# A change to a kernel

A Trainium2 kernel in Tile. Each change is traced through the code before it is run; then its result is given, and at the end why.

## The inputs

From the reference program:

~~~python
D_MODEL = 1024
BATCH = 1
SEQ = 256
DEPTH = 2
CHUNK = 64
N_A = DEPTH // 2
N_B = DEPTH - N_A
N_DENSE = (DEPTH + 1) // 2
N_MOE = DEPTH // 2
GMLP_CHUNK = 128
A_FFN = 6 * D_MODEL
A_HALF = A_FFN // 2
A_GROUPS = 8
A_GROUP_DIM = A_HALF // A_GROUPS
B_HEAD_DIM = 64
B_HEADS = D_MODEL // B_HEAD_DIM
Q_BLOCK = 128
D_FF = ((8 * D_MODEL // 3 + 255) // 256) * 256
N_EXPERTS = 8
TOP_K = 2
D_EXPERT = 7 * D_MODEL // 2
RMS_EPS = 1e-6
NEG_INF = -1e30
kernel_name = "yoco_gmlp_fox_moe_trunk"
_drawn_inputs = setup_inputs
def setup_inputs(seed: int = 0) -> dict:
    key = jax.random.key(seed)
    ks = jax.random.split(key, 24)
    def dense(k, shape, fan_in, s=1.0):
        return jax.random.normal(k, shape, jnp.float32) * (s * fan_in ** -0.5)
    def gain(k, shape):
        return 1.0 + 0.02 * jax.random.normal(k, shape, jnp.float32)
    return {
        "x": jax.random.normal(ks[0], (BATCH, SEQ, D_MODEL), jnp.float32),
        "a_norm_g": gain(ks[1], (N_A, D_MODEL)),
        "a_w_in": dense(ks[2], (N_A, D_MODEL, A_FFN), D_MODEL),
        "a_v_norm_g": gain(ks[3], (N_A, A_HALF)),
        "a_w_spatial": dense(ks[4], (N_A, A_GROUPS, GMLP_CHUNK, GMLP_CHUNK), GMLP_CHUNK, 0.5),
        "a_b_spatial": 1.0 + 0.1 * jax.random.normal(ks[5], (N_A, A_GROUPS, GMLP_CHUNK), jnp.float32),
        "a_w_out": dense(ks[6], (N_A, A_HALF, D_MODEL), A_HALF),
        "f_norm_g": gain(ks[7], (N_DENSE, D_MODEL)),
        "f_w_in": dense(ks[8], (N_DENSE, D_MODEL, 2 * D_FF), D_MODEL),
        "f_w_out": dense(ks[9], (N_DENSE, D_FF, D_MODEL), D_FF),
        "kv_norm_g": gain(ks[10], (D_MODEL,)),
        "kv_w": dense(ks[11], (D_MODEL, 2 * D_MODEL + B_HEADS), D_MODEL),
        "kv_b_f": 4.0 + 0.1 * jax.random.normal(ks[12], (B_HEADS,), jnp.float32),
        "k_norm_g": gain(ks[13], (B_HEAD_DIM,)),
        "b_norm_g": gain(ks[14], (N_B, D_MODEL)),
        "b_w_in": dense(ks[15], (N_B, D_MODEL, 2 * D_MODEL), D_MODEL),
        "q_norm_g": gain(ks[16], (N_B, B_HEAD_DIM)),
        "b_w_out": dense(ks[17], (N_B, D_MODEL, D_MODEL), D_MODEL),
        "m_norm_g": gain(ks[18], (N_MOE, D_MODEL)),
        "m_w_router": dense(ks[19], (N_MOE, D_MODEL, N_EXPERTS), D_MODEL),
        "m_w_in": dense(ks[20], (N_MOE, N_EXPERTS, D_MODEL, 2 * D_EXPERT), D_MODEL),
        "m_w_out": dense(ks[21], (N_MOE, N_EXPERTS, D_EXPERT, D_MODEL), D_EXPERT),
    }
def setup_inputs(seed=0):
    import zlib
    import numpy as np
    out = dict(_drawn_inputs(seed))
    spreads = {}
    factors = {'a_v_norm_g': 3.438,
     'kv_norm_g': 8.0,
     'kv_b_f': 3.807,
     'k_norm_g': 5.066,
     'b_norm_g': 4.507,
     'q_norm_g': 8.0,
     'm_norm_g': 2.68}
    for name, (base, spread) in spreads.items():
        noise = np.random.default_rng([zlib.crc32(name.encode()), seed]).standard_normal(out[name].shape)
        drawn = base * np.exp(spread * noise) if base else spread * noise
        out[name] = __import__('jax').numpy.asarray(drawn.astype(out[name].dtype))
    for name, factor in factors.items():
        out[name] = (out[name] * factor).astype(out[name].dtype)
    return out
~~~

## The kernel

This version passes the check below. Parts that the changes do not touch are left out, as marked.

~~~python
from contextlib import ExitStack
import numpy as np
import concourse.bacc as bacc
import concourse.bass as bass
import concourse.tile as tile
from concourse import mybir
from concourse._compat import with_exitstack
from concourse.bass_utils import run_bass_kernel_spmd
from concourse.masks import make_identity
F32 = mybir.dt.float32
F32R = mybir.dt.float32r
BF16 = mybir.dt.bfloat16
# ... lines 13 to 16 left out
AX = mybir.AxisListType
P = 128
D = 1024
KT = D // P
T = 256
TT = T // P
A_HALF = 3072
GD = 384
# ... lines 25 to 27 left out
NH = 16
HD = 64
# ... lines 30 to 34 left out
HE = HD + 2
BIG = TT * NH * HE
UNIT = 2048
HALF = 1024
N_BIG = 14
N_PARTS = 6
MAGIC = float(0x5F3759DF)
class Stream:
    def __init__(self, nc, big, parts_pool, units, depth):
        self.nc, self.big, self.pool, self.units = nc, big, parts_pool, units
        self.raw, self.parts = [], []
        self.low = nc.vector
        self.next = self.col = 0
        self.set_depth(depth)
    def set_depth(self, depth):
        self.depth = depth
        self.fill()
    def fill(self):
        while len(self.raw) < self.depth and self.next < len(self.units):
            u = self.units[self.next]
            self.next += 1
            if callable(u):
                u()
                continue
            f = u.shape[1]
            t = self.big.tile([P, BIG], F32, name="w_raw", tag="big")
            self.nc.sync.dma_start(t[:, :f], u)
            self.raw.append((t, f))
    def split(self):
        rest = self.split_high()
        return bool(rest and rest())
    def split_high(self):
        if not self.raw:
            return None
        t, f = self.raw[0]
        n = f if f <= HALF else f // 2
        src = t[:, self.col : self.col + n]
        hi = self.pool.tile([P, HALF], F32R, name="w_hi", tag="hi")
        lo = self.pool.tile([P, HALF], F32R, name="w_lo", tag="lo")
        self.nc.scalar.copy(hi[:, :n], src)
        self.parts.append((hi[:, :n], lo[:, :n]))
        self.col += n
        done = self.col == f
# ... lines 78 to 86 stand in the diff
    def ahead(self, held=0, limit=N_PARTS):
        while len(self.parts) < min(N_PARTS - held, limit) and self.split():
            pass
    def take(self, held=0, limit=N_PARTS):
        self.ahead(held + 1 if self.parts else held, limit)
        return self.parts.pop(0)
    def take_one(self):
# ... lines 94 to 99 stand in the diff
    ctx.enter_context(tc.manual_schedule())
    PS = bass.MemoryType.PSUM
    const = ctx.enter_context(tc.tile_pool(name="const", bufs=1))
    bigp = ctx.enter_context(tc.tile_pool(name="bigp", bufs=N_BIG))
# ... lines 104 to 109 stand in the diff
    ps_acc = ctx.enter_context(tc.tile_pool(name="psacc", bufs=4, space=PS))
    def mm_bank():
        return ps_mm.tile([P, 512], F32, name="mm", tag="mm")
    def aux_bank():
        return ps_aux.tile([P, 512], F32, name="aux", tag="aux")
    def acc_bank():
        return ps_acc.tile([P, 512], F32, name="acc", tag="acc")
    def big(dt, name):
        return bigp.tile([P, BIG], dt, name=name, tag="big")
    def bigT(dt, name):
# ... lines 120 to 122 left out
    def tok(t):
        return slice(t * P, (t + 1) * P)
# ... lines 125 to 128 left out
    side = []
    def pop_side(n=1):
        for _ in range(n):
            if side:
                side.pop(0)()
    gain = {}
    def gain_tile():
        return gains.tile([P, D], F32, name="gain", tag="gain")
# ... lines 137 to 140 left out
    h = const.tile([P, TT, D], F32, name="h")
# ... lines 142 to 147 left out
    pa = ga.enter_context(tc.tile_pool(name="pa", bufs=1))
    pb = ga.enter_context(tc.tile_pool(name="pb", bufs=2))
    def load_group(g):
        def go():
            gvs[g] = pb.tile([P, GD], F32, name="gv", tag="gv", bufs=1)
            nc.sync.dma_start(gvs[g], a["a_gv"][g * GD : (g + 1) * GD].partition_broadcast(P))
            wsps[g] = pb.tile([P, P], F32, name="wsp", tag="wsp", bufs=1)
            nc.sync.dma_start(wsps[g], a["a_sp"][g])
        return go
    units = []
    units += [a["a_in"][8, 0][:, : 2 * GD], a["a_in"][8, 0][:, 2 * GD :]]
    units += [lambda: nc.sync.dma_start(h[:, 1, :], a["x"][P:T, :]), a["a_in"][8, 1]]
    for c in range(9, 16):
        units += [a["a_in"][c, 0], a["a_in"][c, 1]]
    units += [load_group(0)]
    for g in range(NG + 1):
        if g < NG:
            units += [a["a_in"][g, 0], a["a_in"][g, 1]]
            if g == NG - 3:
                units += [lambda: load_gain("f_g")]
        if g > 0:
            units += [a["a_out2"][g - 1], a["a_out1"][g - 1]]
    for c in range(NF + 1):
        if c < NF:
            units += [a["f_in"][c, 0], a["f_in"][c, 1]]
        if c > 0:
            units += [a["f_out"][c - 1]]
    units += [a["kv_in"][c, hf] for c in (0, 1) for hf in (0, 1)]
    units += [a["q_in"][c, hf] for c in (0, 1) for hf in (0, 1)]
    units += [a["kv_in"][2, hf] for hf in (0, 1)]
# ... lines 178 to 194 stand in the diff
    wr = const.tile([P, KT * NE], F32, name="wr")
    wr2 = const.tile([P, KT, 2 * NE], F32R, name="wr2")
    def count_up(shape, pattern, base, step, name):
        t = const.tile(shape, F32, name=name)
        nc.gpsimd.iota(t, pattern, base=base, channel_multiplier=step, allow_small_or_imprecise_dtypes=True)
        return t
    iota_e = count_up([P, NE], [[1, NE]], 0, 0, "iota_e")
    iota_1 = count_up([P, T], [[1, T]], 1, 0, "iota_1")
    number = count_up([P, TT], [[P, TT]], 1, 1, "number")
    strict = const.tile([P, P], BF16, name="strict")
# ... lines 205 to 208 left out
    def router_weights():
        nc.gpsimd.dma_start(wr, a["wr"])
        wr3 = wr.rearrange("p (k n) -> p k n", k=KT)
        nc.scalar.copy(wr2[:, :, :NE], wr3)
        nc.vector.tensor_sub(wr2[:, :, NE:], wr3, wr2[:, :, :NE].bitcast(F32))
    def rsqrt(y, ss, scale, steps=False):
# ... lines 215 to 217 left out
        todo = [
            lambda: nc.vector.tensor_scalar(v, ss, scale, EPS, ALU.mult, ALU.add),
            lambda: nc.vector.tensor_scalar(y.bitcast(I32), v.bitcast(I32), -0.5, MAGIC, ALU.mult, ALU.add),
# ... lines 221 to 224 left out
        def newton(c):
            nc.vector.scalar_tensor_tensor(y[:, c], t[:, c], 1.5, y[:, c], ALU.add, ALU.mult)
        for _ in range(3):
            if n > TT:
                todo += [
                    lambda: nc.vector.tensor_mul(t, y, y),
                    lambda: nc.vector.tensor_mul(t, v, t),
                    lambda: newton(slice(0, n)),
                ]
            else:
                todo += [lambda i=i, f=f: f(slice(i, i + 1)) for f in (square_, newton) for i in range(n)]
# ... lines 236 to 242 left out
    def square(t, room=None):
        sq = xn_tile() if room is None else room
        nc.scalar.activation(sq, h[:, t, :], AF.Square, accum_out=ssh[:, t : t + 1])
    def times_gain(xn, t, b, g):
        cs = slice(b * 512, (b + 1) * 512)
        nc.vector.tensor_mul(xn[:, cs], h[:, t, cs], g[:, cs])
    def xn_tile():
        return xnp.tile([P, D], F32, name="xn", tag="xn")
    def normed(t, r, g):
        xn = xn_tile()
        nc.vector.scalar_tensor_tensor(xn, h[:, t, :], r[:, t : t + 1], g, ALU.mult, ALU.mult)
        return xn
    def to_T_half(xn, t, x, b):
        pt = aux_bank().rearrange("p (k n) -> p k n", k=4)
        for k in range(4):
            nc.tensor.transpose(pt[:, k], xn[:, (4 * b + k) * P : (4 * b + k + 1) * P], ident)
        oh = x[0][:, 4 * b : 4 * b + 4, tok(t)]
        ol = x[1][:, 4 * b : 4 * b + 4, tok(t)]
        nc.scalar.copy(oh, pt)
        nc.vector.tensor_sub(ol, pt, oh.bitcast(F32))
    def to_T(xn, t, x):
        for b in range(2):
            to_T_half(xn, t, x, b)
# ... lines 266 to 271 left out
    def natural(bank, x, n, evac, mid=None):
        ps = [bank() for _ in range(TT)]
        for q in range(4):
# ... lines 275 to 279 left out
            if mid is not None and q == 1:
                mid()
            pop_side()
        ws.ahead(1)
        for t in range(TT):
            evac(t, ps[t][:, :n])
    def some_k(ps, x, n, w, t, k0, k1):
        for k in range(k0, k1):
            if k // 2 == len(w):
                w.append(ws.take_one())
            c = k % 2 * n
            mm3(ps[t][:, :n], at(x, k, t), cols(w[k // 2], c, c + n), k == 0, k == KT - 1)
    def natural_first(bank, x, n, evac, halves):
        ps = [bank() for _ in range(TT)]
# ... lines 294 to 299 left out
        ws.ahead(4)
        some_k(ps, x, n, w, 1, 0, 8)
        ws.ahead(1)
        for t in range(TT):
            evac(t, ps[t][:, :n])
    def last_out(part, w, acc, g, x, also=None):
        xn = [xn_tile() for _ in range(TT)]
        def add(t, b):
            hs = h[:, t, b * 512 : (b + 1) * 512]
            nc.vector.tensor_add(hs, hs, acc[t][b])
            times_gain(xn[t], t, b, g)
        for b in range(2):
            for k in w:
                part(k, w[k], 0, b)
            add(0, b)
        for k in w:
            part(k, w[k], 1, 0)
        to_T(xn[0], 0, x)
        add(1, 0)
        ws.split()
        if also is not None:
            also(xn[0], 0)
        for k in w:
            part(k, w[k], 1, 1)
        add(1, 1)
        return [lambda b=b: to_T_half(xn[1], 1, x, b) for b in range(2)], xn[1]
# ... lines 326 to 330 left out
    nothing = acc_bank()
    nc.vector.memset(zeros, 0.0)
    idle()
    def first_norm(t):
        pts = []
        for b in range(2):
            pts.append(aux_bank().rearrange("p (k n) -> p k n", k=4))
# ... lines 338 to 340 left out
        ks = [slice(4 * b, 4 * b + 4) for b in range(2)]
        def hi(b):
            nc.scalar.copy(x[0][:, ks[b], tok(t)], xg[:, ks[b]])
        def lo(b, eng):
            eng.tensor_sub(x[1][:, ks[b], tok(t)], xg[:, ks[b]], x[0][:, ks[b], tok(t)].bitcast(F32))
        for b in range(2):
            nc.vector.tensor_mul(xg[:, ks[b]], pts[b], g_a[:, ks[b], None].to_broadcast([P, 4, P]))
        hi(0)
        lo(0, nc.vector)
        if t == 0:
            idle()
            ws.split()
# ... lines 353 to 358 stand in the diff
    def vcol(t, c):
        o = ((c % 2) * TT + t) * GD
        return vbig[c // 2][:, o : o + GD]
    ssv = pa.tile([P, TT, NG], F32, name="ssv")
    rstd = None
    def norms():
        nonlocal rstd
        rstd = small.tile([P, TT], F32, name="rstd", tag="rstd")
        rsqrt(rstd, ssh, 1.0 / D)
    def warm(func):
        nc.scalar.activation(spare, spare, func)
    def evac_v(c):
        def go(t, ps):
            nc.scalar.activation(vcol(t, c), ps, AF.Gelu, scale=rstd[:, t : t + 1])
            junk = pb.tile([P, GD], F32, name="junk", tag="junk")
# ... lines 374 to 377 left out
    ps, w = [mm_bank() for _ in range(TT)], []
# ... lines 379 to 390 left out
    warm(AF.Gelu)
    ws.ahead(1)
    for t in range(TT):
        evac_v(0)(t, ps[t][:, :GD])
    for c in range(1, NG):
        natural(mm_bank if c % 2 == 0 else acc_bank, x, GD, evac_v(c))
    ss = pa.tile([P, TT], F32, name="ssum")
    rv = pa.tile([P, TT], F32, name="rv")
    nc.vector.tensor_reduce(ss, ssv, AX.X, ALU.add)
    rsqrt(rv, ss, 1.0 / A_HALF)
    yT = {}
    def out_a(g, k, w, t, bs=(0, 1)):
        for b in bs:
            mm3(acc[t][b], at(yT[g], k, t), cols(w, b * 512, (b + 1) * 512), g == 0 and k == 0, g == NG - 1 and k == 2)
    ready = {}
    def prepare(g):
        if g == NG:
            return
        wsp, gv = wsps.pop(g), gvs.pop(g)
        nc.vector.memset(wsp[64:128, 0:64], 0.0)
        todo = [(wsp, pb.tile([P, P], F32R, name="wsh", tag="wsh"), pb.tile([P, P], F32R, name="wsl", tag="wsl"))]
        v2 = big(F32R, "vs")
        for t in range(TT):
            vn = pb.tile([P, GD], F32, name="vn", tag="junk")
            nc.vector.scalar_tensor_tensor(vn, vcol(t, g), rv[:, t : t + 1], gv, ALU.mult, ALU.mult)
            todo.append((vn, *(v2[:, (2 * t + i) * GD : (2 * t + i + 1) * GD] for i in range(2))))
        for src, hi, _ in todo:
            nc.scalar.copy(hi, src)
        for src, hi, lo in todo:
            nc.vector.tensor_sub(lo, src, hi.bitcast(F32))
# ... lines 421 to 424 left out
    def gated(g):
        ut, sp = [], []
        def evac(t, ps):
            u = pb.tile([P, GD], F32, name="u", tag="u")
            nc.scalar.activation(u, ps, AF.Gelu, scale=rstd[:, t : t + 1])
            ut.append(u)
        natural(mm_bank if g else acc_bank, x, GD, evac)
        wsg, *vs = ready.pop(g)
        for t in range(TT):
            sp.append(aux_bank()[:, :GD])
            mm3(sp[t], wsg, vs[t], True, True)
        for t in range(TT):
            nc.vector.scalar_tensor_tensor(ut[t], sp[t], bs[:, g : g + 1], ut[t], ALU.add, ALU.mult)
        return ut
    def transposed_a(g, ys):
        y2 = big(F32R, "y")[:, : 6 * T].rearrange("p (i k n) -> p i k n", i=2, k=3)
        yT[g] = y2[:, 0], y2[:, 1]
        for t in range(TT):
            pt = aux_bank()[:, : 3 * P].rearrange("p (k n) -> p k n", k=3)
# ... lines 444 to 446 left out
            nc.scalar.copy(oh, pt)
            nc.vector.tensor_sub(ol, pt, oh.bitcast(F32))
    first = gated(0)
    side += [lambda: None, lambda: transposed_a(0, first), lambda: prepare(1)]
    for g in range(1, NG):
        ys = gated(g)
        prepare(g + 1)
        if g == 1:
            acc = [[acc_bank() for _ in range(2)] for _ in range(TT)]
# ... lines 456 to 458 left out
                out_a(g - 1, k, w, t)
            if k == 0:
                transposed_a(g, ys)
    x = pairT("xf")
    w = {k: ws.take(held=k) for k in range(3)}
    ws.ahead(3)
    halves, _ = last_out(lambda k, w, t, b: out_a(NG - 1, k, w, t, (b,)), w, acc, gain["f_g"], x)
    load_gain("kv_g")
    ga.close()
# ... lines 468 to 475 stand in the diff
        return g
    gT = {}
    def out_f(c, k, w, t, bs=(0, 1)):
        for b in bs:
            mm3(acc[t][b], at(gT[c], k, t), cols(w, b * 512, (b + 1) * 512), c == 0 and k == 0, c == NF - 1 and k == 1)
    def transposed_f(c, gs):
        gT[c] = (
            pb.tile([P, 2, T], F32R, name="gh", tag="gh"),
            pb.tile([P, 2, T], F32R, name="gl", tag="gl"),
        )
        pt = aux_bank().rearrange("p (k n) -> p k n", k=2)
        for t in range(TT):
            for k in range(2):
                nc.tensor.transpose(pt[:, k, tok(t)], gs[t][:, k * P : (k + 1) * P], ident)
        nc.scalar.copy(gT[c][0], pt)
        nc.vector.tensor_sub(gT[c][1], pt, gT[c][0].bitcast(F32))
    prev = []
    for c in range(NF):
        cur = []
        def evac(t, ps):
            cur.append(swiglu_gate(pb, ps, rstd[:, t : t + 1]))
        if c == 0:
            warm(AF.Silu)
            natural_first(acc_bank, x, 512, evac, [halves[0], lambda: [halves[1](), square(0), square(1), norms()]])
        else:
            natural(mm_bank, x, 512, evac, lambda: transposed_f(c - 1, prev))
            if c == 1:
                acc = [[acc_bank() for _ in range(2)] for _ in range(TT)]
# ... lines 504 to 509 left out
        prev = cur
        if c == NF - 3:
            ws.set_depth(4)
    w = {k: ws.take(held=k) for k in range(2)}
    ws.ahead(3)
    x = pairT("xkv")
    halves, _ = last_out(lambda k, w, t, b: out_f(NF - 1, k, w, t, (b,)), w, acc, gain["kv_g"], x)
    load_gain("b_g")
    gf.close()
    gb = ExitStack()
    pa = gb.enter_context(tc.tile_pool(name="ba", bufs=1))
    pb = gb.enter_context(tc.tile_pool(name="bb", bufs=2))
    p3 = gb.enter_context(tc.tile_pool(name="bc", bufs=3))
# ... lines 523 to 528 stand in the diff
    nc.gpsimd.dma_start(gq, a["q_g"].partition_broadcast(P))
    nc.gpsimd.dma_start(bf, a["b_f"].partition_broadcast(P))
    u01 = pa.tile([P, TT, T], F32, name="u01")
    nc.gpsimd.memset(u01, 1.0)
    for t in range(TT):
        nc.gpsimd.affine_select(
            u01[:, t, :], u01[:, t, :], [[1, T]], ALU.is_ge, 0.0, base=-t * P, channel_multiplier=-1
        )
    mask = pa.tile([P, 3 * P], F32, name="mask")
    nc.gpsimd.memset(mask, 0.0)
# ... lines 539 to 541 left out
    wfh = pa.tile([P, KT, NH], F32R, name="wfh")
    wfl = pa.tile([P, KT, NH], F32R, name="wfl")
    def into(dst, c, scaled):
        def go(t, ps):
            o = dst(t, c)
            ps = ps.rearrange("p (h d) -> p h d", d=HD)
            if scaled:
                nc.scalar.activation(o, ps, AF.Copy, scale=rstd[:, t : t + 1])
            else:
                nc.scalar.copy(o, ps)
        return go
    def head_norm(x, gain_, name):
        ss = pa.tile([P, TT * NH], F32, name=name + "ss")
        r = pa.tile([P, TT * NH], F32, name=name + "r")
        shape = [P, NH, HD]
        def heads(t):
            return x[:, t, :, 0:HD]
        def squares(t):
            sq = xnp.tile([P, D], F32, name="hsq", tag="xn").rearrange("p (h d) -> p h d", d=HD)
            nc.scalar.activation(sq, heads(t), AF.Square)
            nc.vector.tensor_reduce(ss[:, t * NH : (t + 1) * NH], sq, AX.X, ALU.add)
        def by_rstd(t):
            rt = r[:, t * NH : (t + 1) * NH]
# ... lines 565 to 567 left out
        return (
            [lambda t=t: squares(t) for t in range(TT)]
            + [lambda: rsqrt(r, ss, 1.0 / HD)]
# ... lines 571 to 575 left out
    def part_of(x):
        return lambda t, c: x[:, t, 8 * c : 8 * c + 8, 0:HD]
    def heads_T(x, xT, hd, bank=aux_bank):
        pt = bank().rearrange("p (k n) -> p k n", k=2)
        for k in range(2):
            for t in range(TT):
                nc.tensor.transpose(pt[:HE, k, tok(t)], x[:, t, hd + k, :], ident)
        i = hd % KT
        nc.scalar.copy(xT[hd // KT][:HE, i : i + 2, :], pt[:HE])
# ... lines 585 to 590 left out
    fT = pa.tile([NH, T], F32, name="fT")
    def forget():
        wf3 = wf.rearrange("p (k n) -> p k n", k=KT)
        router_weights()
        nc.scalar.copy(wfh, wf3)
        nc.vector.tensor_sub(wfl, wf3, wfh.bitcast(F32))
        nc.vector.tensor_scalar(gq, gq, -(HD**-0.5), None, op0=ALU.mult)
    def forget_mm():
        pf = aux_bank()[:NH, :T]
# ... lines 600 to 602 left out
    def sm(name):
        return pa.tile([P, TT, NH], F32, name=name)
    z, e1, s1, s2, q1, lf = sm("z"), sm("e1"), sm("s1"), sm("s2"), sm("q1"), sm("lf")
    def forget_z():
        pz = aux_bank()[:, : TT * NH].rearrange("p (t n) -> p t n", t=TT)
        for t in range(TT):
            nc.tensor.transpose(pz[:, t], fT[:, tok(t)], ident[:NH, :NH])
            nc.vector.scalar_tensor_tensor(z[:, t], pz[:, t], rstd[:, t : t + 1], bf, ALU.mult, ALU.add)
        nc.vector.scalar_tensor_tensor(e1, z, -1.0, z, ALU.mult, ALU.max)
        nc.scalar.activation(e1, e1, AF.Exp, scale=-1.0)
    def forget_log():
        nc.vector.tensor_scalar(s1, e1, 2.0, None, op0=ALU.add)
# ... lines 615 to 618 left out
        for n in (13, 11, 9, 7, 5, 3):
            nc.vector.scalar_tensor_tensor(q1, q1, 1.0 / n, s2, ALU.add, ALU.mult)
        nc.vector.scalar_tensor_tensor(q1, q1, 1.0, s1, ALU.add, ALU.mult)
        nc.vector.tensor_scalar(z, z, 0.0, None, op0=ALU.min)
        nc.vector.scalar_tensor_tensor(lf, q1, -2.0, z, ALU.mult, ALU.add)
    def forget_sum():
        pc = aux_bank()[:, : TT * NH].rearrange("p (t n) -> p t n", t=TT)
        nc.tensor.matmul(pc[:, 0], u01[:, 0, 0:P], lf[:, 0], start=True, stop=True)
        for t in range(TT):
            nc.tensor.matmul(pc[:, 1], u01[:, t, P:T], lf[:, t], start=t == 0, stop=t == TT - 1)
        nc.vector.tensor_scalar(qn[:, :, :, HD], pc, -1.0, None, op0=ALU.mult)
        nc.vector.tensor_copy(kn[:, :, :, HD + 1], pc)
    def both(*fs):
        return lambda: [f() for f in fs]
    side += [
# ... lines 634 to 638 left out
    natural(acc_bank, x, 512, into(part_of(kn), 1, True))
    side += head_norm(kn, gk, "k")
    side.insert(2, forget_z)
    side.insert(4, forget_log)
    load_gain("m_g")
    qn = heads("qn")
    nc.gpsimd.memset(qn[:, :, :, HD + 1], 1.0)
    nc.gpsimd.memset(kn[:, :, :, HD], 1.0)
    natural(mm_bank, xb, 512, into(part_of(qn), 0, False))
    side += [forget_sum]
    natural(acc_bank, xb, 512, into(part_of(qn), 1, False))
    ws.set_depth(3)
    kT = [bigT(F32, "kT") for _ in range(2)]
    qpieces = head_norm(qn, gq, "q")
    kpieces = [lambda i=i: heads_T(kn, kT, i) for i in range(0, NH, 2)]
    side += [both(q, *kpieces[i : i + 2]) for q, i in zip(qpieces[:4], range(0, 8, 2))] + qpieces[4:]
    vn = bigN(F32, "vn")
    v_into = [
        into(lambda t, c: vn[:, t, c * 512 : (c + 1) * 512].rearrange("p (h d) -> p h d", d=HD), c, True)
# ... lines 658 to 662 left out
    todo = list(range(0, NH, 2))
    for db in range(KT):
        w = ws.take()
        pg = acc_bank()[:, :T]
# ... lines 667 to 669 left out
        if side:
            pop_side()
        else:
            heads_T(qn, qT, todo.pop(0))
    warm(AF.Exp)
    og = (bigT(F32R, "ogh"), bigT(F32R, "ogl"))
    ws.set_depth(4)
# ... lines 677 to 679 left out
    blocks = ((0, slice(0, P)), (1, slice(P, 3 * P)))
    def scores(hd):
        ps = aux_bank()[:, : 3 * P]
        q, k = (x[hd // KT][:HE, hd % KT] for x in (qT, kT))
        for t, cs in blocks:
            nc.tensor.matmul(ps[:, cs], q[:, tok(t)], k[:, : (t + 1) * P], start=True, stop=True)
        return ps
    def exps(hd, ps):
        pr = ring(hd % 3)
        mx = p3.tile([P, 2], F32, name="mx", tag="mx")
        dn = p3.tile([P, 2], F32, name="dn", tag="dn")
        for t, cs in blocks:
            nc.vector.tensor_tensor_reduce(
                out=pr[:, cs], in0=ps[:, cs], in1=mask[:, cs], scale=1.0, scalar=FAR,
                op0=ALU.add, op1=ALU.min, accum_out=mx[:, t : t + 1],
            )
        for t, cs in blocks:
            nc.scalar.activation(
                pr[:, cs], pr[:, cs], AF.Exp, bias=mx[:, t : t + 1], scale=-1.0, accum_out=dn[:, t : t + 1]
            )
        return pr, dn
    def probs(pr, dn):
        nc.vector.reciprocal(dn, dn)
        for t, cs in blocks:
            nc.vector.tensor_scalar(pr[:, cs], pr[:, cs], dn[:, t : t + 1], None, op0=ALU.mult)
    def probs_T(hd, pr):
        pt = mm_bank()[:, : 3 * P]
        for c in range(3):
            nc.tensor.transpose(pt[:, c * P : (c + 1) * P], pr[:, c * P : (c + 1) * P], ident)
# ... lines 709 to 742 stand in the diff
        for q in range(4):
            w = ws.take()
            for t in range(TT):
                for k2 in range(2):
                    k = 2 * q + k2
                    mm3(ps[t], at(x, k, t), cols(w, k2 * 512, (k2 + 1) * 512), k == 0, k == KT - 1)
                    if k == KT - 1:
                        v_into[1](t, ps[t])
                    yield
    ws.low = nc.gpsimd
    pieces = last_values()
    for st in range(NH - 1):
        attend(st)
        for _ in range(2 if st < 5 else 1):
            next(pieces, None)
        if todo:
            heads_T(qn, qT, todo.pop(0), acc_bank)
    acc = [[acc_bank() for _ in range(2)] for _ in range(TT)]
    def out_b(k, w, t, bs=(0, 1)):
        for b in bs:
            mm3(acc[t][b], at(og, k, t), cols(w, b * 512, (b + 1) * 512), k == 0, k == KT - 1)
    N_LAST = 3
    for k in range(KT - N_LAST):
        if k < 4:
            attend(NH - 1 + k)
        if k == 3:
            ws.low = nc.vector
            ws.set_depth(10)
# ... lines 771 to 774 left out
    ws.ahead(N_LAST)
    xr = pairT("xr")
    xns = {}
    def parts_of(xn, t):
        hi = xnp.tile([P, D], F32R, name="xnh", tag="xn")
        square(t, hi)
        nc.scalar.copy(hi, xn)
        pool, tag = (gains, "gain") if t else (xnp, "xn")
        lo = pool.tile([P, D], F32R, name="xnl", tag=tag)
        nc.vector.tensor_sub(lo, xn, hi.bitcast(F32))
        xns[t] = hi, lo
    _, xn1 = last_out(lambda k, w, t, b: out_b(k, w, t, (b,)), w, acc, gain["m_g"], xr, parts_of)
    gb.close()
# ... lines 788 to 793 stand in the diff
    slot = pa.tile([P, TT, NE], F32, name="slot")
    info = pa.tile([P, TT, NE, 6], F32R, name="info")
    most = pa.tile([P, 1], I32, name="most")
    l2 = pa.tile([P, TT, 2, NE], F32, name="l2")
    lg = pa.tile([P, TT, NE], F32, name="rlg")
    top = pa.tile([P, TT, 8], F32, name="top")
    idx = pa.tile([P, TT, 8], U32, name="idx")
    idf = pa.tile([P, TT, 8], F32, name="idf")
    ex = pa.tile([P, TT], F32, name="ex")
    p1 = pa.tile([P, TT], F32, name="p1")
# ... lines 804 to 809 stand in the diff
    def chunk0(t, k0, k1):
        some_k(ps0, xr, 512, w, t, k0, k1)
    root = rsqrt(rm, ssh, 1.0 / D, steps=True)
    def pop_root(n):
        for _ in range(min(n, len(root))):
            root.pop(0)()
    chunk0(0, 0, 4)
    to_T_half(xn1, 1, xr, 0)
    ws.split()
# ... lines 819 to 822 left out
    pl = aux_bank()[: 2 * NE, :T]
# ... lines 824 to 826 left out
    lT = pb.tile([P, T], F32, name="lT", tag="put")[: 2 * NE]
    nc.vector.tensor_copy(lT, pl)
    pop_root(3)
    chunk0(1, 0, 2)
    pz = aux_bank()[:, : TT * 2 * NE].rearrange("p (t i n) -> p t i n", t=TT, i=2)
# ... lines 832 to 834 left out
    route = [
        lambda: nc.vector.tensor_copy(l2, pz),
        lambda: nc.vector.tensor_add(lg, l2[:, :, 0], l2[:, :, 1]),
        lambda: [nc.vector.max(top[:, t], lg[:, t]) for t in range(TT)],
        lambda: [nc.vector.max_index(idx[:, t], top[:, t], lg[:, t]) for t in range(TT)],
        lambda: nc.vector.tensor_copy(idf, idx),
    ]
    for f in route:
        f()
        pop_root(1)
    for t in range(TT):
# ... lines 846 to 851 stand in the diff
    nc.tensor.matmul(pp[:, 1], ones, chosen[:, 0], start=True, stop=False)
    nc.tensor.matmul(pp[:, 1], strict, chosen[:, 1], start=False, stop=True)
    pn = aux_bank()[:, :NE]
    for t in range(TT):
# ... lines 856 to 861 stand in the diff
            info[:, :, :, 3], rm[:, :, None].to_broadcast([P, TT, NE]), info[:, :, :, 1].bitcast(F32)
        )
        nc.gpsimd.tensor_copy(info[:, :, :, 4], number[:, :, None].to_broadcast([P, TT, NE]))
        nc.gpsimd.tensor_scalar(p1, ex, 1.0, None, op0=ALU.add)
        nc.vector.reciprocal(p1, p1)
        nc.gpsimd.tensor_mul(p2, ex, p1)
        nc.gpsimd.tensor_sub(gate, chosen, o1)
        nc.gpsimd.tensor_mul(gate, gate, p2[:, :, None].to_broadcast([P, TT, NE]))
        nc.gpsimd.tensor_mul(o1, o1, p1[:, :, None].to_broadcast([P, TT, NE]))
        nc.gpsimd.tensor_add(gate, gate, o1)
        nc.gpsimd.tensor_copy(info[:, :, :, 0], gate)
# ... lines 873 to 884 stand in the diff
        def choose(p):
            pick[p] = pb.tile([P, TT, 2, P], F32R, name="pick", tag="pick", bufs=1)
            for t in range(TT):
                for r in range(2):
# ... lines 889 to 895 stand in the diff
            for k2 in range(2):
                i = 0
                for t in range(TT):
                    for x in xns[t]:
                        lhs = x[:, (k + k2) * P : (k + k2 + 1) * P]
                        nc.tensor.matmul(ps[:, k2], lhs, rhs[t], start=i == 0, stop=i == 3)
                        i += 1
            gh, gl = (g[:, k : k + 2] for g in xgs[p])
            nc.scalar.copy(gh, ps)
            nc.vector.tensor_sub(gl, ps, gh.bitcast(F32))
        def slot_info(e):
            ps = aux_bank()[:, :6]
            for t in range(TT):
                nc.tensor.matmul(ps, pick[e // 2][:, t, e % 2], info[:, t, e], start=t == 0, stop=t == TT - 1)
            si = pb.tile([P, 6], F32, name="si", tag="si")
            slot_gate[e] = pb.tile([P, 2], F32, name="sg", tag="sg")
            put[e] = pb.tile([P, T], F32R, name="put", tag="put")
# ... lines 913 to 918 stand in the diff
            nc.scalar.copy(gh, pt)
# ... lines 920 to 927 stand in the diff
            return in_parts(pt)
        def weighted(e, acc, b):
            r = slot_gate[e][:, 0:1]
            if b == 0:
                ym[e] = big(F32R, "ym")
            yh, yl = (ym[e][:, i * 512 : (i + 1) * 512] for i in (b, 2 + b))
            nc.scalar.activation(yh, acc[b], AF.Copy, scale=r)
            nc.vector.scalar_tensor_tensor(yl, acc[b], r, yh.bitcast(F32), ALU.mult, ALU.subtract)
            ys[e, b] = yh, yl
        def scatter(e, b, t, final):
            cs = slice(b * 512, (b + 1) * 512)
            ps = mm_bank() if final and b else aux_bank()
            for i, y in enumerate(ys[e, b]):
                nc.tensor.matmul(ps, put[e][:, tok(t)], y, start=i == 0, stop=i == 1)
            nc.vector.tensor_add(h[:, t, cs], h[:, t, cs], ps)
            if final:
                nc.sync.dma_start(out[tok(t), cs], h[:, t, cs])
        def leave(e, acc, final):
            return [lambda b=b: weighted(e, acc, b) for b in range(2)] + [
                lambda b=b, t=t: scatter(e, b, t, final) for b in range(2) for t in range(TT)
            ]
        def out_m(e, j, acc, g):
            last = j == NJ - 1
            w = [ws.take(held=1 if k == 1 and last else 0) if last else None for k in range(2)]
            order = [(k, b) for b in range(2) for k in range(2)] if last else [(k, b) for k in range(2) for b in range(2)]
            for k, b in order:
                if w[k] is None:
                    w[k] = ws.take()
# ... lines 956 to 969 stand in the diff
                for t in range(TT):
                    rhs = pick[0][:, t].rearrange("p r n -> p (r n)")
                    for i in range(2):
                        lhs = first[t][i][:, k * P : (k + 1) * P]
                        nc.tensor.matmul(pt[:, k], lhs, rhs, start=t + i == 0, stop=t + i == 2)
# ... lines 975 to 994 stand in the diff
            e, j = divmod(s, NJ)
            if j == 0:
                acc = [acc_bank() for _ in range(2)]
            ps = acc_bank() if s == 1 and before else mm_bank()
# ... lines 999 to 1004 stand in the diff
                    side.append(lambda p=p: choose(p))
                    side.extend(lambda p=p, k=k: gather(p, k) for k in range(0, KT, 2))
                side.append(lambda e=e: slot_info(e + 1))
            final = s == NE * NJ - 1
            for q in range(4):
                w = ws.take(limit=4 if final else N_PARTS)
                for k2 in range(2):
# ... lines 1012 to 1031 stand in the diff
        gT = transposed_m(prev[3])
        while side:
            pop_side()
        out_m(*prev[:3], gT)
        for f in leave(prev[0], prev[2], True):
            f()
# ... lines 1038 to 1044 stand in the diff
    aps = {}
    for name, x in arrays.items():
        aps[name] = nc.dram_tensor("in_" + name, x.shape, mybir.dt.from_np(x.dtype), kind="ExternalInput").ap()
    out = nc.dram_tensor("out", (T, D), F32, kind="ExternalOutput").ap()
    with tile.TileContext(nc) as tc:
        trunk(tc, aps, out)
    r = run_bass_kernel_spmd(nc, [{"in_" + n: x for n, x in arrays.items()}], core_ids=[0])
    return r.results[0]["out"].reshape(1, T, D)
def layouts(inputs):
    i = {n: np.asarray(x) for n, x in inputs.items()}
# ... lines 1055 to 1062 left out
    def rows(w, k):
        return c(w.reshape(-1, k, P, D).transpose(0, 2, 1, 3)).reshape(-1, P, k * D)
    o = {}
    o["x"] = c(i["x"].reshape(T, D))
# ... lines 1067 to 1069 left out
    o["a_g"] = c(i["a_norm_g"].reshape(KT, P).T)
    o["a_in"] = k_chunks(i["a_w_in"][0], 16, GD)
    ao = rows(i["a_w_out"][0], 3)
    o["a_out2"], o["a_out1"] = c(ao[:, :, : 2 * D]), c(ao[:, :, 2 * D :])
    o["a_sp"] = c(i["a_w_spatial"][0].transpose(0, 2, 1))
    o["a_bs"] = c(i["a_b_spatial"][0].T)
# ... lines 1076 to 1078 left out
    o["kv_in"] = k_chunks(kv[:, : 2 * D], 4, 512)
    o["wf"] = c(kv[:, 2 * D :].reshape(KT, P, NH).transpose(1, 0, 2)).reshape(P, KT * NH)
    o["b_f"] = c(i["kv_b_f"].reshape(NH))
    bw = i["b_w_in"][0]
    o["q_in"] = k_chunks(bw[:, :D], 2, 512)
    gw = bw[:, D:].reshape(KT, P, 4, 2, P).transpose(2, 1, 3, 0, 4)
# ... lines 1085 to 1088 left out
    o["m_out"] = rows(i["m_w_out"][0], 2).reshape(NE, NJ, P, UNIT)
    return o
~~~

## The check

Each version is built for the chip and then run in the instruction-level simulator with its race detector on. The run must end, and the outputs must be finite and agree with the reference within bounds. A version can fail by a data race, a semaphore race, a deadlock, NaN or inf, wrong values, a read of memory that it has not written, or a refusal by the build. The simulator fills memory that was never written with NaN and refuses most reads of bytes that still belong to an earlier tile. Tile gives a tile its slot at its first write; tiles of one tag take their slots in the order in which the code first writes them, while other ready work may be reordered; a deadlock over slots is found when the kernel is built.

## Change 1, to the kernel above

~~~diff
--- before.py
+++ after.py
@@ -78,9 +78,9 @@
         if done:
             self.raw.pop(0)
             self.col = 0
-        def rest():
-            self.low.tensor_sub(lo[:, :n], src, hi[:, :n].bitcast(F32))
-            if done:
+        def rest(low=None, fill=True):
+            (low or self.low).tensor_sub(lo[:, :n], src, hi[:, :n].bitcast(F32))
+            if done and fill:
                 self.fill()
             return True
         return rest
@@ -94,6 +94,8 @@
         if not self.parts:
             self.split()
         return self.parts.pop(0)
+def phase(nc, pool, size):
+    nc.gpsimd.memset(pool.tile([P, size // 4], F32, name="phase"), 0.0)
 @with_exitstack
 def trunk(ctx: ExitStack, tc: tile.TileContext, a, out):
     nc = tc.nc
@@ -104,6 +106,8 @@
     parts_pool = ctx.enter_context(tc.tile_pool(name="parts", bufs=N_PARTS))
     gains = ctx.enter_context(tc.tile_pool(name="gains", bufs=1))
     small = ctx.enter_context(tc.tile_pool(name="small", bufs=2))
+    pads = ctx.enter_context(tc.tile_pool(name="pads", bufs=1))
+    phase(nc, pads, 64)
     xnp = ctx.enter_context(tc.tile_pool(name="xnp", bufs=4))
     ps_mm = ctx.enter_context(tc.tile_pool(name="psmm", bufs=2, space=PS))
     ps_aux = ctx.enter_context(tc.tile_pool(name="psaux", bufs=2, space=PS))
@@ -178,17 +182,19 @@
     units += [a["gate_in"][u] for u in range(4)]
     units += [a["kv_in"][3, hf] for hf in (0, 1)]
     units += [a["b_out"][u] for u in range(4)]
-    def moe_units():
+    def moe_units(dense_first):
         r = []
         for s in range(NE * NJ):
             e, j = divmod(s, NJ)
             r += [a["m_in"][e, j, 0], a["m_in"][e, j, 1]]
-            if s > 0:
+            if dense_first and s == 2:
+                r += [a["m_out"][0, 0]]
+            if s > (1 if dense_first else 0):
                 r += [a["m_out"][(s - 1) // NJ, (s - 1) % NJ]]
         last = a["m_out"][NE - 1, NJ - 1]
         r += [last[:, :HALF], last[:, HALF:]]
         return r
-    units += moe_units()
+    units += moe_units(True)
     ws = Stream(nc, bigp, parts_pool, units, 6)
     ident = const.tile([P, P], F32, name="ident")
     make_identity(nc, ident)
@@ -353,6 +359,7 @@
         hi(1)
         lo(1, nc.gpsimd)
     first_norm(0)
+    phase(nc, pa, 96)
     bs = pa.tile([P, NG], F32, name="bs")
     nc.gpsimd.dma_start(bs, a["a_bs"])
     vbig = [big(F32, "v") for _ in range(4)]
@@ -468,8 +475,9 @@
     ws.set_depth(8)
     gf = ExitStack()
     pb = gf.enter_context(tc.tile_pool(name="fb", bufs=2))
-    def swiglu_gate(pool, ps, r):
-        s = pool.tile([P, 256], F32, name="silu", tag="silu", bufs=1)
+    def swiglu_gate(pool, ps, r, s=None):
+        if s is None:
+            s = pool.tile([P, 256], F32, name="silu", tag="silu", bufs=1)
         g = pool.tile([P, 256], F32, name="glu", tag="glu")
         nc.scalar.activation(s, ps[:, 0:256], AF.Silu, scale=r)
         nc.vector.scalar_tensor_tensor(g, ps[:, 256:512], r, s, ALU.mult, ALU.mult)
@@ -523,6 +531,7 @@
     gk = pa.tile([P, HD], F32, name="gk")
     gq = pa.tile([P, HD], F32, name="gq")
     bf = pa.tile([P, NH], F32, name="bf")
+    phase(nc, pa, 64)
     wf = pa.tile([P, KT * NH], F32, name="wf")
     nc.gpsimd.dma_start(wf, a["wf"])
     nc.gpsimd.dma_start(gk, a["k_g"].partition_broadcast(P))
@@ -709,34 +718,33 @@
         pT = ring(3 + hd % 2)
         nc.scalar.copy(pT, pt)
         return pT
-    def values(hd, pT, po):
-        r = hd % 2
-        o = po[r * HD : (r + 1) * HD, :T]
-        hs = slice(hd * HD, (hd + 1) * HD)
-        nc.tensor.matmul(o, vn[:, 0, hs], pT[:, 0:T], start=True, stop=False)
-        nc.tensor.matmul(o[:, P:T], vn[:, 1, hs], pT[:, T : 3 * P], start=False, stop=True)
+    def values(i, po):
+        pT = [pTs.pop(2 * i + r) for r in range(2)]
+        for t, cs in ((0, slice(0, T)), (1, slice(T, 3 * P))):
+            for r in range(2):
+                hs = slice((2 * i + r) * HD, (2 * i + r + 1) * HD)
+                o = po[r * HD : (r + 1) * HD, t * P : T]
+                nc.tensor.matmul(o, vn[:, t, hs], pT[r][:, cs], start=t == 0, stop=t == 1, skip_group_check=True)
     def gated_values(i, po):
         o1 = pb.tile([P, T], F32, name="o1", tag="o1")
         nc.vector.tensor_mul(o1, po[:, :T], gateT[:, i, :])
         nc.gpsimd.tensor_copy(og[0][:, i, :], o1)
         nc.gpsimd.tensor_sub(og[1][:, i, :], o1, og[0][:, i, :].bitcast(F32))
     prs, pTs = {}, {}
-    po = None
     def attend(st):
-        nonlocal po
         if st < NH:
             ps = scores(st)
+        pair = 0 <= st - 3 < NH and st % 2 == 0
+        if pair:
+            po = acc_bank() if st < NH - 1 else aux_bank()
+            values((st - 3) // 2, po)
         if 0 <= st - 2 < NH:
             pTs[st - 2] = probs_T(st - 2, prs.pop(st - 2)[0])
-        if 0 <= st - 3 < NH:
-            if st % 2 == 1:
-                po = acc_bank() if st < NH - 1 else aux_bank()
-            values(st - 3, pTs.pop(st - 3), po)
         if st < NH:
             prs[st] = exps(st, ps)
         if 0 <= st - 1 < NH:
             probs(*prs[st - 1])
-        if 0 <= st - 3 < NH and st % 2 == 0:
+        if pair:
             gated_values((st - 3) // 2, po)
     def last_values():
         ps = [acc_bank() for _ in range(TT)]
@@ -788,6 +796,7 @@
     ws.set_depth(12)
     pa = ctx.enter_context(tc.tile_pool(name="ma", bufs=1))
     pb = ctx.enter_context(tc.tile_pool(name="mb", bufs=2))
+    phase(nc, pa, 96)
     gate = pa.tile([P, TT, NE], F32, name="gate")
     o1 = pa.tile([P, TT, NE], F32, name="o1m")
     chosen = pa.tile([P, TT, NE], BF16, name="chosen")
@@ -804,6 +813,7 @@
     p2 = pa.tile([P, TT], F32, name="p2")
     mostf = pa.tile([P, 1], F32, name="mostf")
     rm = pa.tile([P, TT], F32, name="rm")
+    rms = pa.tile([P, TT, 2], F32R, name="rms")
     nc.gpsimd.memset(info.bitcast(F32), 0.0)
     w = []
     ps0 = [mm_bank() for _ in range(TT)]
@@ -846,6 +856,7 @@
         nc.vector.tensor_scalar(o1[:, t], iota_e, idf[:, t, 0:1], None, op0=ALU.is_equal)
     for t in range(TT):
         nc.vector.scalar_tensor_tensor(chosen[:, t], iota_e, idf[:, t, 1:2], o1[:, t], ALU.is_equal, ALU.add)
+    pop_root(len(root))
     lows = [ws.split_high() for _ in range(4)]
     pp = aux_bank()[:, : TT * NE].rearrange("p (t n) -> p t n", t=TT)
     nc.tensor.matmul(pp[:, 0], strict, chosen[:, 0], start=True, stop=True)
@@ -856,6 +867,12 @@
         nc.tensor.matmul(pn, ones, chosen[:, t], start=t == 0, stop=t == TT - 1)
     chunk0(1, 6, 8)
     nc.vector.scalar_tensor_tensor(slot, pp, 1.0, chosen, ALU.add, ALU.mult)
+    nc.vector.tensor_sub(ex, top[:, :, 1], top[:, :, 0])
+    nc.vector.tensor_mul(ex, ex, rm)
+    nc.scalar.activation(ex, ex, AF.Exp)
+    warm(AF.Silu)
+    nc.vector.tensor_copy(rms[:, :, 0], rm)
+    nc.vector.tensor_sub(rms[:, :, 1], rm, rms[:, :, 0].bitcast(F32))
     def weigh():
         nc.gpsimd.tensor_copy(info[:, :, :, 1], rm[:, :, None].to_broadcast([P, TT, NE]))
         nc.gpsimd.tensor_sub(
@@ -873,12 +890,6 @@
         nc.gpsimd.tensor_sub(info[:, :, :, 2], gate, info[:, :, :, 0].bitcast(F32))
         nc.vector.tensor_reduce(mostf, pn, AX.X, ALU.max)
         nc.vector.tensor_copy(most, mostf)
-    def root_and_ex():
-        pop_root(len(root))
-        nc.vector.tensor_sub(ex, top[:, :, 1], top[:, :, 0])
-        nc.vector.tensor_mul(ex, ex, rm)
-        nc.scalar.activation(ex, ex, AF.Exp)
-        warm(AF.Silu)
     def experts(ws, base, before):
         slots = iota_1[:, base : base + P]
         pick, xgs, slot_gate, put, ys, ym, first = {}, {}, {}, {}, {}, {}, {}
@@ -889,7 +900,7 @@
                     e = 2 * p + r
                     nc.vector.tensor_scalar(pick[p][:, t, r], slots, slot[:, t, e : e + 1], None, op0=ALU.is_equal)
         def gather(p, k, bank=aux_bank):
-            if k == 0:
+            if p not in xgs:
                 xgs[p] = pairT("xg")
             ps = bank().rearrange("p (k n) -> p k n", k=2)
             rhs = [pick[p][:, t].rearrange("p r n -> p (r n)") for t in range(TT)]
@@ -913,6 +924,12 @@
             nc.vector.tensor_copy(si, ps)
             nc.vector.tensor_add(slot_gate[e], si[:, 0:2], si[:, 2:4])
             nc.vector.tensor_scalar(put[e], iota_1, si[:, 4:5], None, op0=ALU.is_equal)
+        def slot_rms():
+            ps = aux_bank()[:, :2]
+            for t in range(TT):
+                nc.tensor.matmul(ps, pick[0][:, t, 0], rms[:, t], start=t == 0, stop=t == TT - 1)
+            slot_gate[0] = pb.tile([P, 2], F32, name="sg", tag="sg")
+            nc.vector.tensor_reduce(slot_gate[0][:, 1:2], ps, AX.X, ALU.add)
         def in_parts(pt):
             gh = pb.tile([P, 2, P], F32R, name="mgh", tag="mgh")
             gl = pb.tile([P, 2, P], F32R, name="mgl", tag="mgl")
@@ -920,8 +937,6 @@
             nc.vector.tensor_sub(gl, pt, gh.bitcast(F32))
             return gh, gl
         def transposed_m(g):
-            if callable(g):
-                return g()
             pt = aux_bank()[:, : 2 * P].rearrange("p (k n) -> p k n", k=2)
             for k in range(2):
                 nc.tensor.transpose(pt[:, k], g[:, k * P : (k + 1) * P], ident)
@@ -956,14 +971,14 @@
                 mm3(acc[b], (g[0][:, k], g[1][:, k]), cols(w[k], b * 512, (b + 1) * 512), j == 0 and k == 0, last and k == 1)
                 if b == 1 and not last:
                     pop_side()
-        def first_g(t):
-            if t == 0:
-                first["g"] = xnp.tile([P, D], F32R, name="g0", tag="xn")
-            g = swiglu_gate(pb, ps0[t], rm[:, t : t + 1])
-            gh, gl = (first["g"][:, (2 * t + i) * 256 : (2 * t + i + 1) * 256] for i in range(2))
-            nc.scalar.copy(gh, g)
-            nc.vector.tensor_sub(gl, g, gh.bitcast(F32))
-            first[t] = gh, gl
+        def first_g():
+            room = xnp.tile([P, D], F32R, name="g0", tag="xn")
+            gs = [swiglu_gate(pb, ps0[t], rm[:, t : t + 1], pb.tile([P, T], F32, name="silu2", tag="put")) for t in range(TT)]
+            for t in range(TT):
+                first[t] = [room[:, (2 * t + i) * 256 : (2 * t + i + 1) * 256] for i in range(2)]
+                nc.scalar.copy(first[t][0], gs[t])
+            for t in range(TT):
+                nc.vector.tensor_sub(first[t][1], gs[t], first[t][0].bitcast(F32))
         def first_rows():
             pt = aux_bank().rearrange("p (k n) -> p k n", k=2)
             for k in range(2):
@@ -975,20 +990,19 @@
             return in_parts(pt[:, :, :P])
         choose(0)
         prev = None
+        if before:
+            lows.pop(0)()
+            lows.pop(0)(nc.gpsimd, fill=False)
         for k in range(0, KT, 2):
             gather(0, k, acc_bank)
-            if before and k in (0, 4):
-                lows.pop(0)()
-            if before and k == 2:
-                root_and_ex()
         if before:
+            ws.fill()
             lows.pop(0)()
-            for t in range(TT):
-                first_g(t)
             lows.pop(0)()
+            before()
+            first_g()
             ws.ahead()
             acc = [acc_bank() for _ in range(2)]
-            prev = (0, 0, acc, first_rows)
         else:
             slot_info(0)
         for s in range(1 if before else 0, NE * NJ):
@@ -999,6 +1013,8 @@
             cs = slice((e % 2) * P, (e % 2 + 1) * P)
             if s == 3 and before:
                 ws.set_depth(9)
+            if s == 3 and before:
+                side.append(lambda: slot_info(0))
             if j == 3 and e < NE - 1:
                 if e % 2 == 1:
                     p = e // 2 + 1
@@ -1012,20 +1028,19 @@
                     k = 2 * q + k2
                     x = tuple(g[:, k, cs] for g in xgs[e // 2])
                     mm3(ps, x, cols(w, k2 * 512, (k2 + 1) * 512), k == 0, k == KT - 1)
-                if q == (3 if s == 1 and before else 1) and prev is not None:
+                if q == 0 and s == 2 and before:
+                    gT0 = first_rows()
+                if q == 1 and prev is not None:
                     gT = transposed_m(prev[3])
-                    if before and s == 1:
-                        before()
                 if q == 3:
                     pop_side()
             if s == 1 and before:
+                slot_rms()
+            g = swiglu_gate(pb, ps, slot_gate[e][:, 1:2])
+            if s == 2 and before:
+                out_m(0, 0, acc, gT0)
+            if prev is not None:
                 out_m(*prev[:3], gT)
-                ws.ahead(1)
-                slot_info(0)
-            g = swiglu_gate(pb, ps, slot_gate[e][:, 1:2])
-            if prev is not None:
-                if s > 1 or not before:
-                    out_m(*prev[:3], gT)
                 if prev[1] == NJ - 1:
                     side[0:0] = leave(prev[0], prev[2], False)
             prev = (e, j, acc, g)
@@ -1038,7 +1053,7 @@
     experts(ws, 0, weigh)
     count = nc.values_load(most[0:1, 0:1], min_val=0, max_val=T)
     with tc.If(count > P):
-        experts(Stream(nc, bigp, parts_pool, moe_units(), 4), P, None)
+        experts(Stream(nc, bigp, parts_pool, moe_units(False), 4), P, None)
 def kernel(**inputs):
     arrays = layouts(inputs)
     nc = bacc.Bacc("TRN2", target_bir_lowering=False, num_devices=1)
~~~

### Trace

1. The diff, in order.
   - `rest` gains `low` and `fill`: engine choice, and deferral of refilling tag `big`.
   - `phase` adds unread pad tiles in `pads` (64 B) and in the three `pa` pools (96, 64, 96 B).
   - `moe_units(dense_first)` moves unit `m_out[0,0]` behind the weights of s=2.
   - `swiglu_gate` takes an optional `s`.
   - `values` does a pair of heads in one call; `attend` runs it only on even `st`, before `probs_T`.
   - `rms` (F32R, [P,2,2]) is added; the root and `ex` move ahead of `experts`.
   - `gather` tests `p not in xgs`; `slot_rms` is new; `first_g` becomes one call with tiles of tag `put`.
   - The order of `lows`, `before`, `first_rows`, `out_m` and `slot_info(0)` changes.

2. Pad tiles. `nc.gpsimd.memset(pool.tile(...), 0.0)` writes SBUF, legal for that engine, and nobody reads the result. Each pool gets one such tile. Growth in the last phase is 64+96 B of pads and 16 B of `rms`, under 200 B. Large visible terms: `big` 14·8448=118272, parts 6·2·4096=49152, `gains` 4096, `xnp` 16384, `h` 8192, total 196096. The pool `mb` shows `pick` 2048, `put` 2048, `glu` 2048, `silu` 1024, `mgh`+`mgl` 4096 and about 128 small, or 11392. That gives 207488. The small constants and `ma` add roughly 4 to 5 KiB, against about 208 KiB. Several `const` shapes are in left-out lines, so the total cannot be closed. It is tight and remains a residual risk; no printed line shows an overflow.

3. Do the pair heads exist when `values` pops them? At st=4, `(st-3)//2` is 0 and heads 0 and 1 are popped; `probs_T` made them at st=2 and st=3. At st=10, i=3: heads 6 and 7, from st=8 and 9. At st=18, i=7: heads 14 and 15, from st=16 and 17. `attend(NH - 1 + k)` with k=3 reaches 18. Every pop finds its key.

4. Is `ring(3 + hd % 2)` overwritten early? At st=4, head 2 goes to ring 3, where head 0 lay. `values` is now issued before `probs_T`, so the read precedes the copy in code, and the dependency tracking orders the ScalarE write after the matmul reads.

5. PSUM groups of `values`. t=0 writes `po[r*64:(r+1)*64, 0:256]` with start=True for r=0, then r=1. By the Trainium skill's "PSUM — Partial Sum Buffer", a starting matmul clears the bank's bits only in the 32-partition quadrants it writes. r=0 clears quadrants 0-1 and r=1 clears 2-3, so neither wipes the other. t=1 writes columns 128:256 with start=False where both bits are set: it adds. Right operands: `pT[:, 0:256]` is 256 wide and `pT[:, 256:384]` is 128 wide, matching `t * P : T`. Sums are correct.

6. Banks for `po`. Up to st=14 it comes from `acc_bank`. `last_values` yields 16 times and is exhausted before then (2 per step for st 0-4, then 1), so its two banks end by about st=11. Meanwhile two banks plus `po` plus a `heads_T` bank make four. At st=16 and 18 all four hold `acc`, and `po` is from `aux_bank`; no `scores` runs there. `out_b` goes only to k=4 in that loop, and `og[4]` is written at st=12.

7. Weight order. Units with dense_first: s0 in,in; s1 in,in; s2 in,in,out00,out01; s3 in,in,out02. Takes: s=0 by `chunk0`; s=1 four parts, `prev` None, no output unit; s=2 four parts, `out_m(0, 0, acc, gT0)` takes two, then `out_m(*prev[:3], gT)` with prev=(0,1) takes two; s=3 takes out02. They match. The second call uses `moe_units(False)`, starts at s=0 and takes out00 at s=1, matching the old order.

8. `lows`. Four high parts are made; rests run 0, 1 on gpsimd without fill, then the gathers, `ws.fill()`, 2 and 3. All four run before the first take in s=1. `lo`, `src` and `hi` are SBUF, legal for gpsimd. Can the early fill deadlock? At depth 12 the list has 12 raws, plus the pair `xg`, plus a popped raw still read by rest 2: 15 against 14. The extra write is a load on the sync queue, while rests 2 and 3 need only vector, a `lo` slot and finished copies. They proceed, free the raw, and the load follows. No cycle forms. `xg` is first written before the fill.

9. The root. `pop_root(len(root))` now finishes `rm` before `ex` and `rms` read it; `top` was written by `route`. `rms[:, :, 0]` and `[:, :, 1]` are both written before `slot_rms`. `pn` keeps its aux bank until `weigh` reduces it; only acc banks are requested between, so the two aux banks suffice.

10. `first_g`. Two `silu2` tiles take the two `put` slots; `lT` was used by the earlier transposes and is free. Two `glu` tiles fit bufs=2, and both are finished with before g of s=1. `room` is the fourth `xn`: hi0, lo0 and hi1 occupy three, while lo1 lives in `gains`. `ps0` is read there before s=2 requests an mm bank.

11. Is `slot_gate[0]` column 1 there at s=1? `slot_rms` is called just before `swiglu_gate`, sums hi and lo of the picked scale, and writes exactly `1:2`. Column 0 stays unwritten but is read only by `weighted`, after `slot_info(0)` has put a full tile in the dictionary. That is queued at s=3, ahead of `slot_info(1)`, and popped long before `leave` at s=13. Tag `sg`: the third tile replaces the first, whose readers are all earlier. `put[0]` and `put[1]` reuse the `silu2` slots.

12. At s=2, `first_rows` yields one `mgh`/`mgl` pair at q=0 and `transposed_m` the second at q=1; bufs=2 holds both. `pick[0]` is live until choose(1), much later. `acc` is first written by `out_m(0,0)` with start at j=0, k=0, and j=1 then accumulates. At s=1, `ps` on an acc bank uses the slot of a finished gather.

13. Weighing. No fault was found. The riskiest new access is the interleaved start in `values`, closed by the quadrant split `po[r * HD : (r + 1) * HD, ...]`; next is the half-written `slot_gate[0]`, closed by `side.append(lambda: slot_info(0))` at s=3. The forecast is a pass, with a small doubt over total SBUF space.

Verdict before the run: it passes the check (chance of passing: 86 in 100).

### Result

The version deadlocked.

~~~text
DeadlockException: Deadlock detected!
Tile xgl_5371 (needed by I-5382, InstTensorTensor from kernel.py::916) is waiting for a slot of tag 'big' of pool 'bigp' (bufs=14); all of that tag's slots are held by w_raw_5048, w_raw_5050, w_raw_5052, w_raw_5054, w_raw_5056, w_raw_5058, w_raw_5064, w_raw_5098, w_raw_5159, w_raw_5180, w_raw_5182, w_raw_5365, w_raw_5367, xgh_5370.
Tile acc_5453 (needed by I-5454, InstMatmult from kernel.py::130) is waiting for a slot of tag 'acc' (without tag= or offset=, a tile's tag is its name) of pool 'psacc' (bufs=4); all of that tag's slots are held by acc_5372, acc_5383, acc_5394, acc_5405.
If the tiles on a line above must be live at the same time, raise bufs= for their tag or give some of them another tag.
  line 1064, in kernel: with tile.TileContext(nc) as tc:
~~~

## Trying a fix

The message gives 13 raw weights and `xgh_5370` all 14 `big` slots; `xgl_5371` waits. `rest` refills by default, and the change moved `lows.pop(0)()` before the gathers. `w_raw_5365` and `w_raw_5367` precede `xgh_5370`, so this first rest refilled: the stream likely stood half-way through a raw. Its first high part finished that raw and the third finished the next, so two raws had left the list and the refill brought it from 10 back to 12. With the raw that `lows[2]` still reads, that makes 13. Vector holds gather's subtraction, waiting for xgl, ahead of `lows[2]`: a cycle. `acc_5453` waits behind the four gather banks. The repair must hold back both early refills; `ws.fill()` after the gathers already supplies them.

~~~diff
--- before.py
+++ after.py
@@ -992,5 +992,5 @@
         prev = None
         if before:
-            lows.pop(0)()
+            lows.pop(0)(fill=False)
             lows.pop(0)(nc.gpsimd, fill=False)
         for k in range(0, KT, 2):
~~~

Before the gathers, 10 listed raws, the raw of `lows[2]` and two `xg` tiles need 13 of 14 slots, whichever early rest finishes a raw. The later `ws.fill()` gets one slot at once; its second load waits on the sync queue until `lows[2]`, which needs no new `big` slot. No space is added. The remaining risk is a second fault after the gathers that the deadlock hid, in slots or values; none shows in the printed order. Chance of passing: 87 in 100.

The patched version passed the check.

The patched version passed, not run on a chip. The patch cures the fault for the check. The early rests stay ahead of the gathers, and given up is only the refill issued before them. At the parity the try gives, the second rest finishes no raw, so "must hold back both early refills" is too strong: only the first needed the flag. The left-out lines hide the count of the parts, so the try says "likely", but the message and the patch fix that parity: a first rest that finished no raw would have refilled nothing, and the flag would have changed nothing.

## Why change 1 failed

The rule comes from the message and `N_BIG = 14`: the raws that cannot be released and both `xg` tiles must fit together until the gathers finish. In the starting kernel `gather(0, 0, acc_bank)` stood before the first `lows.pop(0)()`, so both `xg` tiles were written before the refill, and only a load had to wait for a slot.

On a chip. The build stops while the instructions are being ordered, so no program exists and nothing reaches a chip.

The trace in hindsight. Step 8 went wrong. It said rests "0, 1 on gpsimd without fill", but the code is `lows.pop(0)()` followed by `lows.pop(0)(nc.gpsimd, fill=False)`: the first rest runs on `self.low`, then vector, and may fill. The step examined only the later `ws.fill()` and assumed that `xg` gets its slots before any refill.

It also never asked which half of a raw `self.col` stood at. The printed calls likely count to five parts, as some lines between them are left out: `ws.ahead(N_LAST)` 3, the `ws.split()` in `last_out` 4, the one after `to_T_half(xn1, 1, xr, 0)` 5. An odd count makes the first of the four highs finish a raw, which agrees with the message; trying both parities would have exposed the case.

Its remark that the rests "need only vector" missed that vector itself can wait, at `tensor_sub(gl, ...)` ahead of the third rest. Its 15 against 14 is harmless where the waiting tile is a load on the sync queue, as in the patched version.

Step 11 has a slip without effect on the result: `D_EXPERT` is 3584 and `m_out` is cut into rows of 256, so `NJ` is 14, and `prev[1] == NJ - 1` first holds at s=14, so `leave` is queued there and not at s=13.

To carry over. When a refill is moved ahead of the first write of other tiles of the same tag, count the slots at that write for both positions within a split unit, including popped tiles whose last reader comes later on the queue that will wait.
